# A change to a kernel

A Trainium2 kernel in Tile. Each change is traced through the code before it is run; then its result is given, and at the end why.

## The inputs

From the reference program:

~~~python
D_MODEL = 1024
BATCH = 1
SEQ = 512
DEPTH = 1
SSD_EXPAND = 2
SSD_D_INNER = SSD_EXPAND * D_MODEL
SSD_HEAD_DIM = 64
SSD_N_HEADS = SSD_D_INNER // SSD_HEAD_DIM
SSD_N_GROUPS = 4
SSD_HEADS_PER_GROUP = SSD_N_HEADS // SSD_N_GROUPS
SSD_D_STATE = 128
SSD_CONV_WIDTH = 4
SSD_CHUNK = 128
SSD_CONV_DIM = SSD_D_INNER + 2 * SSD_N_GROUPS * SSD_D_STATE
DT_MIN = 1e-3
DT_MAX = 1e-1
SC_WIDTH = D_MODEL
SC_CONV_WIDTH = 3
N_BRANCHES = 2
D_FF = 2816
FFN_CONV_WIDTH = 3
EPS = 1e-6
IN_SPLIT_SIZES = (SSD_D_INNER, SSD_CONV_DIM, SSD_N_HEADS,
                  SC_WIDTH, SC_WIDTH, SC_WIDTH, N_BRANCHES * D_MODEL)
D_IN_PROJ = sum(IN_SPLIT_SIZES)
HEAD_DIM = 64
MIX_WIDTH = D_MODEL
FOURIER_WIDTH = MIX_WIDTH // 2
ATTN_WIDTH = MIX_WIDTH - FOURIER_WIDTH
N_FOURIER_GROUPS = FOURIER_WIDTH // HEAD_DIM
N_SLOTS = ATTN_WIDTH // HEAD_DIM
DILATED_CONFIGS = ((128, 1), (512, 4), (2048, 16))
N_CFG = len(DILATED_CONFIGS)
N_ATTN_HEADS = N_SLOTS * N_CFG
NORM_EPS = 1e-6
def setup_inputs(seed=0):
    out = dict(first_inputs(seed))
    for name, value in second_inputs(seed + 1).items():
        if name != "x":
            out[name + "_2"] = value
    return out
def setup_inputs(seed=0):
    import zlib
    import numpy as np
    out = dict(_drawn_inputs(seed))
    spreads = {}
    factors = {'mix_post_g': 3.247,
     'ssd_conv_b': 8.0,
     'ssd_d': 4.335,
     'ssd_norm_g': 5.893,
     'ffn_pre_g': 2.853,
     'ffn_post_g': 3.795,
     'ffn_conv_b': 6.899,
     'norm_w_2': 6.819,
     'q_norm_w_2': 8.0,
     'k_norm_w_2': 8.0}
    for name, (base, spread) in spreads.items():
        noise = np.random.default_rng([zlib.crc32(name.encode()), seed]).standard_normal(out[name].shape)
        drawn = base * np.exp(spread * noise) if base else spread * noise
        out[name] = __import__('jax').numpy.asarray(drawn.astype(out[name].dtype))
    for name, factor in factors.items():
        out[name] = (out[name] * factor).astype(out[name].dtype)
    return out
~~~

## The kernel

This version passes the check below. Parts that the changes do not touch are left out, as marked.

~~~python
from contextlib import ExitStack
import concourse.bass as bass
import concourse.tile as tile
from concourse import mybir
from concourse._compat import with_exitstack
F32 = mybir.dt.float32
F32R = mybir.dt.float32r
I32 = mybir.dt.int32
AF = mybir.ActivationFunctionType
ALU = mybir.AluOpType
AX = mybir.AxisListType
S = 512
D = 1024
EPS = 1e-6
DI = 2048
NH = 32
DFF = 2816
KFF = DFF // 128
O_XBC = 2048
O_DT = 5120
O_SC = 5152
O_GT = 8224
@with_exitstack
def hybrid_fourier_attention_kernel(ctx: ExitStack, tc: tile.TileContext, A: dict, out: bass.AP):
# ... lines 25 to 28 left out
    cst = ctx.enter_context(tc.tile_pool(name="cst", bufs=1))
    wp = ctx.enter_context(tc.tile_pool(name="wp", bufs=2))
    hp = ctx.enter_context(tc.tile_pool(name="hp", bufs=1))
    pp = ctx.enter_context(tc.tile_pool(name="pp", bufs=2, space=bass.MemoryType.PSUM))
    sp = ctx.enter_context(tc.tile_pool(name="sp", bufs=4))
    def psum(tag):
        return pp.tile([128, 512], F32, tag=tag, bufs=4 if tag == "mm" else 2, name=tag)
    def mm(ps, l, r, start, stop):
        nc.tensor.matmul(ps, l, r, start=start, stop=stop)
    def mm3(ps, a, b, start=True, stop=True):
        mm(ps, a[0], b[0], start, False)
        mm(ps, a[0], b[1], False, False)
        mm(ps, a[1], b[0], False, stop)
    def act(o, i, f=AF.Copy, **kw):
        return nc.scalar.activation(out=o, in_=i, func=f, **kw)
    def tt(o, a, b, op):
        return nc.vector.tensor_tensor(out=o, in0=a, in1=b, op=op)
    def ts(o, a, s1, op0, s2=None, op1=None):
        if op1 is None:
            nc.vector.tensor_scalar(out=o, in0=a, scalar1=s1, scalar2=None, op0=op0)
        else:
            nc.vector.tensor_scalar(out=o, in0=a, scalar1=s1, scalar2=s2, op0=op0, op1=op1)
    def stt(o, a, s, b, op0, op1):
        nc.vector.scalar_tensor_tensor(out=o, in0=a, scalar=s, in1=b, op0=op0, op1=op1)
    MUL, ADD, SUB = ALU.mult, ALU.add, ALU.subtract
    ALL = slice(None)
    def split(src, h, l, scale=None):
        if scale is None:
            return act(h, src), tt(l, src, h.bitcast(F32), SUB)
        else:
            act(h, src, scale=scale)
            stt(l, src, scale, h.bitcast(F32), MUL, SUB)
    def cut(p, *ix):
        return tuple(t[ix] for t in p)
    def pair(pool, shape, tag, bufs=1):
        return (pool.tile(shape, F32R, tag=tag + "h", name=tag + "h", bufs=bufs),
                pool.tile(shape, F32R, tag=tag + "l", name=tag + "l", bufs=bufs))
    def rsqrt(v, w):
        t = lambda nm, dt=F32: sp.tile([128, w], dt, tag=f"rs_{nm}{w}", name=nm, bufs=4 if w == 1 else 1)
        y0 = t("y0", I32)
        ts(y0, v.bitcast(I32), -0.5, MUL, float(0x5F3759DF), ADD)
        y = y0.bitcast(F32)
        for last in (False, True):
            a, z, p = t("a"), t("z"), t("p")
            if w == 1:
                stt(z, y, v, y, MUL, MUL)
            else:
                tt(a, y, y, MUL)
                tt(z, a, v, MUL)
            yn = t("y1" if last else "ym")
            if last:
                ts(p, z, -0.5, MUL, 1.5, ADD)
                tt(yn, p, y, MUL)
            else:
                r = t("r")
                ts(p, z, 0.375, MUL, -1.25, ADD)
                tt(r, p, z, MUL)
                stt(yn, r, 1.875, y, ADD, MUL)
            y = yn
        return y
    def rrms(ss, n, w):
        v = sp.tile([128, w], F32, tag=f"rs_v{w}", name="v", bufs=4 if w == 1 else 1)
        ts(v, ss, 1.0 / n, MUL, EPS, ADD)
        return rsqrt(v, w)
    def rrms2(sa, sb):
        t = lambda nm: sp.tile([128, 1], F32, tag=f"rr_{nm}", name=nm)
        e, v, q, y, z, p, r = (t(n) for n in "evqyzpr")
        ts(e, sa, D * EPS, ADD)
        act(q, sb, AF.Sqrt, bias=e)
        tt(v, sb, e, ADD)
        nc.vector.reciprocal(out=y, in_=q)
        stt(z, y, v, y, MUL, MUL)
        ts(p, z, -0.5 * D ** 0.5, MUL, 1.5 * D ** 0.5, ADD)
        tt(r, p, y, MUL)
        return r
    def wraw(w, c0, nc_, k0, nk):
        raw = wp.tile([128, nk, nc_], F32, tag="wr", name="wr")
        nc.sync.dma_start(
            out=raw, in_=w[k0 * 128:(k0 + nk) * 128, c0:c0 + nc_].rearrange("(k p) c -> p k c", p=128))
        return raw
    def wsub(raw):
        sh = [128, raw.shape[1], raw.shape[2]]
        h = wp.tile(sh, F32R, tag="wh", name="wh", bufs=4)
        l = wp.tile(sh, F32R, tag="wl", name="wl", bufs=4)
        split(raw, h, l)
        return (h, l)
    def proj_n(ps, wc, hT, sl=ALL, k0=0):
        nk = wc[0].shape[1]
        for k in range(nk):
            mm3(ps, cut(wc, ALL, k), cut(hT, ALL, k0 + k, sl), k == 0, k == nk - 1)
    def units_n(w, c0, n, hT, fin, k0=0, nk=8, l0=0, tag="mm"):
        box = {}
        per = min(2048 // (nk * 128), n)
        def unit(i):
            if i % per == 0:
                box["raw"] = wraw(w, c0 + i * 128, min(per, n - i) * 128, k0, nk)
            o = (i % per) * 128
            wc = wsub(box["raw"][:, :, o:o + 128])
            ps = psum(tag)
            proj_n(ps, wc, hT, k0=l0)
            fin(i, ps)
        return [lambda i=i: unit(i) for i in range(n)]
    def units_s(w, c0, lhs, fin, first=None, late=None):
        box = {}
        wd = 256 if first else 512
        per = 1024 // wd
        def unit(o, st):
            if st == 0 and o == 0 and first:
                box["w"] = first
            elif st == 0:
                raws = [wraw(w, c0 + o, wd, k0, 2 * per) for k0 in range(0, 8, 2 * per)]
                with after(late):
                    box["w"] = [wsub(r[:, i:i + per]) for r in raws for i in (0, per)]
            ps = psum("mm")
            for k in range(8):
                mm3(ps[:, 0:wd], cut(lhs, ALL, k, slice(st * 128, st * 128 + 128)), cut(box["w"][k // per], ALL, k % per),
                    k == 0, k == 7)
            fin(slice(o, o + wd), st, ps[:, 0:wd])
        return [lambda o=o, st=st: unit(o, st) for o in range(0, 512, wd) for st in range(4)]
    def after(ins):
        stack = ExitStack()
        for i in ins or []:
            stack.enter_context(tc.issue_after(i))
        return stack
    def weave(main, side):
        done = 0
        for i, m in enumerate(main):
            m()
            upto = (i + 1) * len(side) // len(main)
            while done < upto:
                side[done]()
                done += 1
        for f in side[done:]:
            f()
    ident = cst.tile([128, 128], F32, name="ident")
    nc.sync.dma_start(out=ident, in_=A["ident"])
    ones = cst.tile([128, 128], F32, name="ones")
    nc.vector.memset(ones, 1.0)
    NCA, NCB, NCC, NCD = 120, 120, 88, 88
    cols = cst.tile([128, NCA + NCB + NCC + NCD], F32, name="cols")
    def v128(ap):
        return ap.rearrange("(t p) -> t p", p=128)
    def load_cols(parts, c0, n):
        st = sp.tile([128, 128], F32, tag="colst", name="colst", bufs=2)
        r = 0
        for ap, cnt in parts:
            nc.sync.dma_start(out=st[r:r + cnt, :], in_=ap)
            r += cnt
        ps = psum("tr")
        nc.tensor.transpose(ps[:, 0:n], st[0:n, :], ident[0:n, 0:n])
        nc.vector.tensor_copy(cols[:, c0:c0 + n], ps[:, 0:n])
    C_MG, C_AB, C_SCW, C_SG, C_QW, C_KW = 0, 8, 56, 80, 96, 108
    C_CW = NCA
    C_CB = C_CW + 96
    C_FW = NCA + NCB
    C_FW2 = NCA + NCB + NCC
    C_FB = C_FW2 + 44
    def col(i, n=1):
        return cols[:, i:i + n]
    hT = (hp.tile([128, 8, S], F32R, tag="hh", name="hh"), hp.tile([128, 8, S], F32R, tag="hl", name="hl"))
    c_col = cst.tile([128, 8], F32, name="c_col")
    sds = ExitStack()
    sd = sds.enter_context(tc.tile_pool(name="sd", bufs=1))
    start = ExitStack()
    s0 = start.enter_context(tc.tile_pool(name="s0", bufs=1))
    crow = s0.tile([8, 128], F32, name="crow")
    nc.sync.dma_start(out=crow, in_=A["c"].rearrange("o (t p) -> (o t) p", p=128))
    cps = psum("tr")
    nc.tensor.transpose(cps[:, 0:8], crow, ident[0:8, 0:8])
    act(c_col, cps[:, 0:8], AF.Silu)
    xt = []
    for st in range(4):
        t = s0.tile([128, D], F32, tag=f"x{st}", name=f"x{st}")
        nc.sync.dma_start(out=t, in_=x_d[st * 128:(st + 1) * 128, :])
        xt.append(t)
    load_cols(
        [(v128(A["mix_pre_g"][0]), 8), (v128(A["ada_b"][0]), 48),
         (A["sc_conv_w"][0].rearrange("k (t p) -> (k t) p", p=128), 24),
         (v128(A["ssd_norm_g"][0]), 16), (A["q_norm_w_2"].rearrange("(t h) d -> t (h d)", h=2), 12),
         (A["k_norm_w_2"].rearrange("(t h) d -> t (h d)", h=2), 12)], 0, NCA)
    def silu_c(k):
        return c_col[:, k:k + 1]
    for st in range(4):
        sq = s0.tile([128, D], F32, tag="sq", name="sq")
        ss = sp.tile([128, 1], F32, tag="ss", name="ss")
        act(sq, xt[st], AF.Square, accum_out=ss)
        r = rrms(ss, D, 1)
        act(xt[st], xt[st], scale=r)
    sc_segs = [O_SC + D, O_SC + 2 * D, O_SC]
    pss = [psum("mm") for _ in range(4)] + [psum("aux") for _ in range(2)]
    mod = sp.tile([128, 16], F32, tag="mod", name="mod", bufs=1)
    w0 = []
    def mod_k(k):
        raw_a = s0.tile([128, 8, 256], F32, tag="adar", name="adar", bufs=3)
        for i, c0 in ((0, D), (1, 0)):
            nc.sync.dma_start(
                out=raw_a[:, :, i * 128:(i + 1) * 128],
                in_=ada_w[:, c0 + k * 128:c0 + (k + 1) * 128].rearrange("(k p) c -> p k c", p=128))
        raw_w = s0.tile([128, 768], F32, tag="w0r", name="w0r", bufs=3)
        for i, c0 in enumerate(sc_segs):
            nc.sync.dma_start(out=raw_w[:, i * 256:(i + 1) * 256], in_=w_in[k * 128:(k + 1) * 128, c0:c0 + 256])
        pt = psum("tr")
        for st in range(4):
            nc.tensor.transpose(pt[:, st * 128:(st + 1) * 128], xt[st][:, k * 128:(k + 1) * 128], ident)
        acc = s0.tile([128, 256], F32, tag="ada", name="acc0", bufs=2)
        ts(acc, raw_a[:, 0, :], silu_c(0), MUL)
        for j in range(1, 8):
            stt(acc, raw_a[:, j, :], silu_c(j), acc, MUL, ADD)
        ps = psum("tr")
        mm(ps[:, 0:1], acc[:, 0:128], ones[:, 0:1], True, True)
        mm(ps[:, 1:2], acc[:, 128:256], ones[:, 0:1], True, True)
        t1 = sp.tile([128, 1], F32, tag="t1", name="t1")
        ts(t1, ps[:, 0:1], col(C_AB + 8 + k), ADD, 1.0, ADD)
        tt(mod[:, 2 * k:2 * k + 1], t1, col(C_MG + k), MUL)
        tt(mod[:, 2 * k + 1:2 * k + 2], ps[:, 1:2], col(C_AB + k), ADD)
        hf = s0.tile([128, S], F32, tag="hf", name="hf", bufs=2)
        act(hf, pt, AF.Identity, scale=mod[:, 2 * k:2 * k + 1], bias=mod[:, 2 * k + 1:2 * k + 2])
        split(hf, hT[0][:, k, :], hT[1][:, k, :])
        wc = pair(s0, [128, 768], "w0", 3)
        split(raw_w, *wc)
        w0.append(wc)
    def proj_k(k):
        for i, ps in enumerate(pss):
            mm3(ps, cut(w0[k], ALL, slice(i * 128, i * 128 + 128)), cut(hT, ALL, k), k == 0, k == 7)
    mod_k(0)
    for k in range(8):
        if k < 7:
            mod_k(k + 1)
        proj_k(k)
    start.close()
    scs = ExitStack()
    scp = scs.enter_context(tc.tile_pool(name="scp", bufs=2, side="right", reuse_waits="tile"))
    scT = pair(scp, [128, 8, S], "scT")
    load_cols([(A["ssd_conv_w"][0].rearrange("k (t p) -> (k t) p", p=128), 96), (v128(A["ssd_conv_b"][0]), 24)],
              NCA, NCB)
    load_cols([(A["ffn_conv_w"][0, 0:2].rearrange("k (t p) -> (k t) p", p=128), 88)], NCA + NCB, NCC)
    load_cols([(v128(A["ffn_conv_w"][0, 2]), 44), (v128(A["ffn_conv_b"][0]), 44)], NCA + NCB + NCC, NCD)
    wqk = cst.tile([128, 24], F32, name="wqk")
    act(wqk[:, 0:12], col(C_QW, 12), scale=0.125)
    nc.vector.tensor_copy(wqk[:, 12:24], col(C_KW, 12))
    ymix_d = tc.dram_tile([D, S], F32, name="ymix_d")
    gate_d = tc.dram_tile([D, S], F32, name="gate_d")
    mod_d = tc.dram_tile([4, D], F32, name="mod_d")
    arow_d = tc.dram_tile([1, 128 * 128], F32, name="arow_d")
    def sc_tile(j, cs, ph, pb):
        t = scp.tile([128, S], F32, tag="sct", name="sct")
        tt(t, ph, cs, MUL)
        a = scp.tile([128, S], F32, tag="sca", name="sca")
        act(a, t, scale=col(C_SCW + 16 + j))
        stt(a[:, 1:], t[:, :S - 1], col(C_SCW + 8 + j), a[:, 1:], MUL, ADD)
        stt(a[:, 2:], t[:, :S - 2], col(C_SCW + j), a[:, 2:], MUL, ADD)
        tt(a, pb, a, MUL)
        split(a, scT[0][:, j, :], scT[1][:, j, :])
    def sc_evac(pc):
        cs = scp.tile([128, S], F32, tag="cs", name="cs", bufs=3)
        act(cs, pc)
        return cs
# ... lines 286 to 289 left out
    for jp in range(1, 4):
        def fc(i, ps):
            box["c", i] = sc_evac(ps)
        def fh(i, ps):
            box["h", i] = ps
        def fb(i, ps, jp=jp):
            sc_tile(jp * 2 + i, box["c", i], box["h", i], ps)
        main += units_n(w_in, O_SC + D + jp * 256, 2, hT, fc)
        main += units_n(w_in, O_SC + 2 * D + jp * 256, 2, hT, fh)
        main += units_n(w_in, O_SC + jp * 256, 2, hT, fb)
    for jp in range(4):
        def fg(i, ps):
            t2 = scp.tile([128, S], F32, tag="cs", name="t2", bufs=3)
            act(t2, ps, AF.Tanh, scale=0.5)
            box["g", i] = t2
        def fy(i, ps, jp=jp):
            ym = scp.tile([128, S], F32, tag="sct", name="ym")
            stt(ym, box["g", i], 1.0, ps, ADD, MUL)
            r0 = (jp * 2 + i) * 128
            nc.sync.dma_start(out=ymix_d[r0:r0 + 128, :], in_=ym)
        main += units_n(w_in, O_GT + D + jp * 256, 2, hT, fg)
        main += units_n(A["w_sc_out"][0], jp * 256, 2, scT, fy)
    adas = ExitStack()
    adp = adas.enter_context(tc.tile_pool(name="adp", bufs=1, reuse_waits="tile"))
    one_r = adp.tile([128, 1], F32R, name="one_r")
    act(one_r, ones[:, 0:1])
    def ada_row(r, part, half, gain, one):
        c0 = part * D + half * 512
        sl = slice(half * 512, half * 512 + 512)
        acc = adp.tile([128, 512], F32, tag="ada", name="acc1", bufs=2)
        for k0 in (0, 4):
            raw = adp.tile([128, 4, 512], F32, tag="adr", name="adr", bufs=2)
            nc.sync.dma_start(
                out=raw, in_=ada_w[k0 * 128:(k0 + 4) * 128, c0:c0 + 512].rearrange("(k p) c -> p k c", p=128))
            for k in range(4):
                if k0 + k == 0:
                    ts(acc, raw[:, 0, :], silu_c(0), MUL)
                else:
                    stt(acc, raw[:, k, :], silu_c(k0 + k), acc, MUL, ADD)
        row = adp.tile([1, 2, 512], F32, tag="row", name="row")
        nc.sync.dma_start(out=row[:, 0, :], in_=A["ada_b"][:, c0:c0 + 512])
        if gain is not None:
            nc.sync.dma_start(out=row[:, 1, :], in_=gain[:, sl])
        ps = psum("aux")
        parts = pair(adp, [128, 512], "ads")
        split(acc, *parts)
        for i in range(2):
            mm(ps[0:1, :], one_r, parts[i], i == 0, i == 1)
        tt(row[:, 0, :], ps[0:1, :], row[:, 0, :], ADD)
        if gain is not None:
            stt(row[:, 0, :], row[:, 0, :], 1.0 if one else 0.0, row[:, 1, :], ADD, MUL)
        nc.sync.dma_start(out=mod_d[r:r + 1, sl], in_=row[:, 0, :])
    side = []
    for r, (part, gain, one) in enumerate(
            ((2, A["mix_post_g"], False), (3, None, False), (4, A["ffn_pre_g"], True), (5, A["ffn_post_g"], False))):
        for half in range(2):
            side.append(lambda r=r, part=part, half=half, gain=gain, one=one: ada_row(r, part, half, gain, one))
    triu = sd.tile([128, 128], F32, name="triu")
    dbc = sd.tile([128, NH], F32, name="dbc")
    N1 = lambda nm: sd.tile([128, 128], F32, name=nm)
    dt, acs, dcs, eac, cdk = (N1(n) for n in ("dt", "acs", "dcs", "eac", "cdk"))
    def dt_all(i, pdt):
# ... lines 352 to 354 left out
        dtb = dtp.tile([32, 1], F32, name="dtb")
        nc.sync.dma_start(out=dtb, in_=A["ssd_dt_bias"].rearrange("o h -> h o"))
        alog = dtp.tile([128, NH], F32, name="alog")
        nc.sync.dma_start(out=alog, in_=A["ssd_a_log"].broadcast_to([128, NH]))
        dtT = dtp.tile([32, S], F32, name="dtT")
        ts(dtT, pdt[0:32, :], dtb, ADD)
        pt = psum("tr")
        for c in range(4):
            nc.tensor.transpose(pt[:, c * 32:(c + 1) * 32], dtT[:, c * 128:(c + 1) * 128], ident[0:32, 0:32])
        ptv = pt[:, 0:128]
        N2 = lambda nm: dtp.tile([128, 128], F32, name=nm)
        rl, nx, e, den, tq, t2, pl, adt, arow, alast = (
            N2(n) for n in ("rl", "nx", "sp_e", "den", "tq", "tq2", "pl", "adt", "arow", "alast"))
        ts(rl, ptv, 0.0, ALU.max)
        ts(nx, ptv, 0.0, ALU.min)
        stt(nx, nx, 2.0, ptv, MUL, SUB)
        act(e, nx, AF.Exp)
        ts(den, e, 2.0, ADD)
        nc.vector.reciprocal(out=den, in_=den)
        tt(tq, e, den, MUL)
        tt(t2, tq, tq, MUL)
        ts(pl, t2, 1.0 / 17, MUL, 1.0 / 15, ADD)
        for n in (13, 11, 9, 7, 5, 3, 1):
            tt(pl, pl, t2, MUL)
            ts(pl, pl, 1.0 / n, ADD)
        tt(pl, pl, tq, MUL)
        stt(dt, pl, 2.0, rl, MUL, ADD)
        ea = dtp.tile([128, NH], F32, name="ea")
        act(ea, alog, AF.Exp)
        v3 = lambda t: t.rearrange("p (c h) -> p c h", c=4)
        tt(v3(adt), v3(dt), ea.unsqueeze(1).to_broadcast([128, 4, NH]), MUL)
        ts(adt, adt, -1.0, MUL)
        pa = psum("tr")
        mm(pa[:, 0:128], triu, adt, True, True)
        mm(pa[:, 128:256], ones, adt, True, True)
        mm(pa[:, 256:384], adt, triu, True, True)
        nc.vector.tensor_copy(acs, pa[:, 0:128])
        nc.vector.tensor_copy(alast, pa[:, 128:256])
        nc.vector.tensor_copy(arow, pa[:, 256:384])
        nc.sync.dma_start(out=arow_d.rearrange("o (r l) -> (o r) l", l=128), in_=arow)
        tt(dcs, alast, acs, SUB)
        act(dcs, dcs, AF.Exp)
        act(eac, acs, AF.Exp)
        act(cdk, alast, AF.Exp)
    main += units_n(w_in, O_DT, 1, hT, dt_all)
    weave(main[:6], [])
    weave(main[6:-3], side)
# ... lines 402 to 406 left out
    accp = acc_s.enter_context(tc.tile_pool(name="accp", bufs=1, side="right", reuse_waits="tile"))
    yacc = accp.tile([128, 8, S], F32, name="yacc")
    ssd = ExitStack()
    s1 = ssd.enter_context(tc.tile_pool(name="s1", bufs=1, reuse_waits="tile"))
    def hb(t, c, g):
        return t[:, c * 32 + g * 8:c * 32 + g * 8 + 8].unsqueeze(2).to_broadcast([128, 8, 64])
    def h8(t):
        return t.rearrange("p (h d) -> p h d", h=8)
    def conv_silu(ps, t, a):
        act(a, ps, AF.Identity, scale=col(C_CW + 72 + t), bias=col(C_CB + t))
        for j in (1, 2, 3):
            stt(a[:, j:], ps[:, :S - j], col(C_CW + (3 - j) * 24 + t), a[:, j:], MUL, ADD)
        act(a, a, AF.Silu)
        return a
    def transposes(src):
        ps = psum("tr")
        for c in range(4):
            nc.tensor.transpose(ps[:, c * 128:(c + 1) * 128], src[:, c * 128:(c + 1) * 128], ident)
        return ps
    G = [dict() for _ in range(4)]
    def xs_units(g):
        def fin(i, ps):
            if i == 0:
                G[g]["xs"] = s1.tile([128, 4, 512], F32, tag="xs", name="xs", bufs=2)
            a = conv_silu(ps, g * 4 + i, s1.tile([128, S], F32, tag="cv", name="cv", bufs=3))
            act(G[g]["xs"][:, :, i * 128:(i + 1) * 128], transposes(a).rearrange("p (c n) -> p c n", c=4))
        return units_n(w_in, O_XBC + g * 512, 4, hT, fin)
    def bc_units(g):
        def fb(i, ps):
            bT = conv_silu(ps, 16 + g, s1.tile([128, S], F32, tag="bT", name="bT", bufs=2))
            G[g]["B"] = bT
            G[g]["Bn"] = pair(s1, [128, S], "Bn")
            split(transposes(bT), *G[g]["Bn"])
        def fc(i, ps):
            G[g]["C"] = conv_silu(ps, 20 + g, s1.tile([128, S], F32, tag="cT", name="cT", bufs=1))
            G[g]["Cp"] = pair(s1, [128, S], "Cp")
            split(G[g]["C"], *G[g]["Cp"])
        return units_n(w_in, O_XBC + DI + g * 128, 1, hT, fb) + units_n(w_in, O_XBC + DI + 512 + g * 128, 1, hT, fc)
    def z_units(g):
        def fin(sl, st, ps):
            z = s1.tile([128, 512], F32, tag="z", name="z", bufs=5)
            act(z, ps, AF.Silu)
            G[g].setdefault("z", []).append(z)
        return units_s(w_in, g * 512, hT, fin)
    def ssd_steps(g):
        q = G[g]
        st_ = {}
        def scores():
            ps = psum("aux")
            for c in range(4):
                sl = slice(c * 128, (c + 1) * 128)
                mm(ps[:, sl], q["B"][:, sl], q["C"][:, sl], True, True)
            q["scm"] = s1.tile([128, 4, 128], F32, tag="scm", name="scm")
            tt(q["scm"], ps.rearrange("p (c l) -> p c l", c=4), triu.unsqueeze(1).to_broadcast([128, 4, 128]), MUL)
            q["ss"] = sp.tile([128, 4], F32, tag="ss4", name="ss4", bufs=2)
        def prep(c):
            m = s1.tile([128, 8, 128], F32, tag="m", name="m", bufs=2)
            r0 = (c * 32 + g * 8) * 128
            nc.sync.dma_start(out=m.rearrange("p h l -> p (h l)"), in_=arow_d[:, r0:r0 + 1024].broadcast_to([128, 1024]))
            for h in range(8):
                ci = c * 32 + g * 8 + h
                ts(m[:, h, :], m[:, h, :], acs[:, ci:ci + 1], SUB, 0.0, ALU.min)
            act(m, m, AF.Exp)
            tt(m, m, q["scm"][:, c, :].unsqueeze(1).to_broadcast([128, 8, 128]), MUL)
            xd = s1.tile([128, 512], F32, tag="xd", name="xd", bufs=2)
            tt(h8(xd), h8(q["xs"][:, c, :]), hb(dt, c, g), MUL)
            st_[c] = m, xd
        def states(c):
            xdd = s1.tile([128, 512], F32, tag="xdd", name="xdd")
            tt(h8(xdd), h8(st_[c][1]), hb(dcs, c, g), MUL)
            pst = psum("aux")
            xp = pair(s1, [128, 512], "xp")
            split(xdd, *xp)
            mm3(pst, cut(q["Bn"], ALL, slice(c * 128, (c + 1) * 128)), xp)
            new = s1.tile([128, 512], F32, tag="state", name="state", bufs=2)
            if c == 0:
                act(new, pst)
            else:
                tt(h8(new), h8(st_["state"]), hb(cdk, c, g), MUL)
                tt(new, pst, new, ADD)
            st_["new"] = new
            st_["np"] = pair(s1, [128, 512], "np", 2)
            split(new, *st_["np"])
        def out_y(c):
            m, xd = st_[c]
            yd = psum("aux")
            for h in range(8):
                hs = slice(h * 64, h * 64 + 64)
                mm(yd[:, hs], m[:, h, :], xd[:, hs], True, True)
            y = s1.tile([128, 512], F32, tag="y", name="y", bufs=2)
            tt(h8(y), h8(q["xs"][:, c, :]), dbc[:, g * 8:g * 8 + 8].unsqueeze(2).to_broadcast([128, 8, 64]), MUL)
            tt(y, yd, y, ADD)
            if c:
                yo = psum("aux")
                mm3(yo, cut(q["Cp"], ALL, slice(c * 128, (c + 1) * 128)), st_["sp"])
                yt = s1.tile([128, 512], F32, tag="yt", name="yt")
                tt(h8(yt), h8(yo), hb(eac, c, g), MUL)
                tt(y, y, yt, ADD)
            z = q["z"][c]
            tt(z, y, z, MUL)
            act(y, z, AF.Square, accum_out=q["ss"][:, c:c + 1])
            st_["state"], st_["sp"] = st_.get("new"), st_.get("np")
        def norm():
            r = rrms(q["ss"], 512, 4)
            for c in range(4):
                ts(q["z"][c], q["z"][c], r[:, c:c + 1], MUL)
            q["yT"] = pair(accp, [128, 4, S], "yT")
        def out_t(i):
            pt = psum("tr")
            for c in range(4):
                nc.tensor.transpose(pt[:, c * 128:(c + 1) * 128], q["z"][c][:, i * 128:(i + 1) * 128], ident)
            split(pt, q["yT"][0][:, i, :], q["yT"][1][:, i, :], col(C_SG + g * 4 + i))
        steps = [scores, lambda: prep(0)]
        for c in range(4):
            if c < 3:
                steps += [lambda c=c: prep(c + 1), lambda c=c: states(c)]
            steps.append(lambda c=c: out_y(c))
        steps.append(norm)
        steps += [lambda i=i: out_t(i) for i in range(4)]
        return steps
    def so_units(g):
        def fin(n, ps):
            if g == 0:
                act(yacc[:, n, :], ps)
            else:
                tt(yacc[:, n, :], ps, yacc[:, n, :], ADD)
        box = {}
        def unit(n):
            if n % 4 == 0:
                box["raw"] = wraw(A["w_ssd_out"][0], n * 128, 512, g * 4, 4)
            if n % 2 == 0:
                o = (n % 4) * 128
                box["w"] = wsub(box["raw"][:, :, o:o + 256])
            ps = psum("mm")
            for k in range(4):
                mm3(ps, cut(box["w"], ALL, k, slice((n % 2) * 128, (n % 2) * 128 + 128)), cut(G[g]["yT"], ALL, k),
                    k == 0, k == 3)
            fin(n, ps)
        return [lambda n=n: unit(n) for n in range(8)]
    def gate_units(n0, nn):
        def fin(n, ps):
            t1 = s1.tile([128, S], F32, tag="cv", name="t1g", bufs=3)
            act(t1, ps, AF.Tanh, scale=0.5)
            nc.sync.dma_start(out=gate_d[(n0 + n) * 128:(n0 + n + 1) * 128, :], in_=t1)
        return units_n(w_in, O_GT + n0 * 128, nn, hT, fin)
    for f in xs_units(0) + bc_units(0):
        f()
    weave(z_units(0), [])
    for g in range(4):
        main = so_units(g - 1) if g else gate_units(0, 2)
        main = main + (xs_units(g + 1) + bc_units(g + 1) if g < 3 else gate_units(2, 6))
        weave(main, ssd_steps(g))
        if g < 3:
# ... lines 560 to 563 left out
    gr = grs.enter_context(tc.tile_pool(name="gr", bufs=1, reuse_waits="tile"))
    def row_tile(pool, ap, nm):
        t = pool.tile([128, D], F32, tag=nm, name=nm, bufs=1)
        nc.sync.dma_start(out=t, in_=ap.broadcast_to([128, D]))
        return t
    mixs = ExitStack()
    mp = mixs.enter_context(tc.tile_pool(name="mp", bufs=2, reuse_waits="tile"))
    gg1 = row_tile(mp, mod_d[0:1, :], "gg1")
    sh2, a2 = (row_tile(mp, mod_d[i:i + 1, :], nm) for i, nm in ((1, "sh2"), (2, "a2")))
    mixT = pair(mp, [128, 8, S], "mixT")
    f1 = [mp.tile([128, 512], F32, tag=f"f{st}", name=f"f{st}", bufs=1) for st in range(4)]
    po = [psum("mm") for _ in range(4)]
    box = {}
    for n in range(8):
# ... lines 578 to 584 left out
        t1 = mp.tile([128, S], F32, tag="t1", name="t1r")
        nc.sync.dma_start(out=t1, in_=gate_d[n * 128:(n + 1) * 128, :])
        ym = mp.tile([128, S], F32, tag="ym", name="ymr")
        nc.sync.dma_start(out=ym, in_=ymix_d[n * 128:(n + 1) * 128, :])
        py = psum("aux")
# ... lines 590 to 592 left out
        tt(yacc[:, n, :], py, yacc[:, n, :], ADD)
        stt(t1, t1, 1.0, yacc[:, n, :], ADD, MUL)
        tt(t1, t1, ym, ADD)
        split(t1, mixT[0][:, n, :], mixT[1][:, n, :], 0.5)
        for st in range(4):
            mm3(po[st], cut(mixT, ALL, n, slice(st * 128, st * 128 + 128)), cut(box["v"], ALL, n % 2), n == 0, n == 7)
# ... lines 599 to 603 left out
    def new_hT(nm):
        return (hp.tile([128, 8, S], F32R, tag="hh", name=nm + "h"), hp.tile([128, 8, S], F32R, tag="hl", name=nm + "l"))
    def second_half(op, W, k0, lhs, f, part, load, gg, store, a, b, dst, ahead):
        nk = len(lhs)
        pss = [psum("aux" if st < 2 else "mm") for st in range(4)]
        pre, xrs, ends = [], [], []
        for st in range(4):
            xr = op.tile([128, D], F32, tag="xr", name="xr", bufs=3)
            load(xr, st)
            xrs.append(xr)
            ss = op.tile([128, 2], F32, tag=f"ss{st}", name=f"ss{st}")
            q = op.tile([128, 512], F32, tag="q", name="q")
            act(q, f[st], AF.Square, accum_out=ss[:, 0:1])
            tt(f[st], f[st], gg[:, 0:512], MUL)
            pre.append(ss)
        def go(w, st, k):
            mm3(pss[st], cut(lhs[k], ALL, slice(st * 128, st * 128 + 128)), w, k == 0, k == nk - 1)
# ... lines 621 to 631 left out
        for st in range(4):
            for k in range(8):
                go(cut(ws[k // 2], ALL, k % 2), st, lead + k)
            xr, ps, ss = xrs[st], pss[st], pre[st]
            if part is not None:
                tt(part[st], ps, part[st], ADD)
                ps = part[st]
            q = op.tile([128, 512], F32, tag="q", name="q")
            act(q, ps, AF.Square, accum_out=ss[:, 1:2])
            t = op.tile([128, 512], F32, tag="t", name="t")
            tt(t, ps, gg[:, 512:1024], MUL)
            r = rrms2(ss[:, 0:1], ss[:, 1:2])
            s3 = sp.tile([128, 2], F32, tag="s3", name="s3")
            xa = op.tile([128, D], F32, tag="xa", name="xa")
            for h, src in ((0, f[st]), (1, t)):
                sl = slice(h * 512, h * 512 + 512)
                stt(xr[:, sl], src, r, xr[:, sl], MUL, ADD)
                act(q, xr[:, sl], AF.Square, accum_out=s3[:, h:h + 1])
                tt(xa[:, sl], xr[:, sl], a[:, sl], MUL)
            store(xr, st)
            r = rrms2(s3[:, 0:1], s3[:, 1:2])
            sc = slice(st * 128, (st + 1) * 128)
            for h in range(2):
                sl = slice(h * 512, h * 512 + 512)
                if b is None:
                    ts(xa[:, sl], xa[:, sl], r, MUL)
                else:
                    stt(xa[:, sl], xa[:, sl], r, b[:, sl], MUL, ADD)
                pt = psum("tr")
                for k in range(4):
                    c = (h * 4 + k) * 128
                    nc.tensor.transpose(pt[:, k * 128:(k + 1) * 128], xa[:, c:c + 128], ident)
                last = split(pt.rearrange("p (k s) -> p k s", k=4), dst[0][:, h * 4:h * 4 + 4, sc], dst[1][:, h * 4:h * 4 + 4, sc])
            ends.append([i.ins for i in last])
        return ends
    h2T = new_hT("h2")
    fws = ExitStack()
    fw = fws.enter_context(tc.tile_pool(name="fw", bufs=1, side="right", reuse_waits="tile"))
    wcs0 = {}
    w_up, w_down = A["w_up"][0], A["w_down"][0]
    def ffn_ahead():
        for i, c0 in enumerate((0, DFF)):
            raw = wraw(w_up, c0, 256, 0, 8)
            for j in range(2):
                wcs0[i, j] = pair(fw, [128, 8, 128], f"w{i}{j}")
                split(raw[:, :, j * 128:(j + 1) * 128], *wcs0[i, j])
    with tc.tile_pool(name="op1", bufs=1, side="right", reuse_waits="tile") as op:
        ends = second_half(op, A["w_o"][0], 0, [cut(mixT, ALL, k) for k in range(8)], f1, None,
                    lambda t, st: nc.sync.dma_start(out=t, in_=x_d[st * 128:(st + 1) * 128, :]), gg1,
                    lambda t, st: nc.sync.dma_start(out=x1_d[st * 128:(st + 1) * 128, :], in_=t), a2, sh2, h2T, ffn_ahead)
    mixs.close()
    ff = ExitStack()
    fp = ff.enter_context(tc.tile_pool(name="fp", bufs=2, reuse_waits="tile"))
    part = [[fp.tile([128, 512], F32, tag=f"pt{st}{h}", name=f"pt{st}{h}", bufs=1) for st in range(4)] for h in range(2)]
    def conv3(ps, t, nm):
        a = fp.tile([128, S], F32, tag=nm, name=nm)
        act(a, ps, AF.Identity, scale=col(C_FW2 + t), bias=col(C_FB + t))
        stt(a[:, 1:], ps[:, :S - 1], col(C_FW + 44 + t), a[:, 1:], MUL, ADD)
        stt(a[:, 2:], ps[:, :S - 2], col(C_FW + t), a[:, 2:], MUL, ADD)
        return a
    def perm(t):
        return t.rearrange("p (i a b) -> p b a i", a=4, b=4)
    def bai(t):
        return t.rearrange("p (b a i) -> p b a i", a=4, b=4)
# ... lines 696 to 698 left out
    KA = 12
    def ffn_pair(n, pg, pv):
        ga = conv3(pg, n, "ga")
        act(ga, ga, AF.Silu)
        va = conv3(pv, KFF + n, "va")
        tt(ga, ga, va, MUL)
        f = pair(fp, [128, S], "fT", KA)
        act(bai(f[0]), perm(ga))
        tt(bai(f[1]), perm(ga), bai(f[0].bitcast(F32)), SUB)
        fT.append(f)
    for jp in range(KFF // 2):
        order = ((0, 0), (0, 1), (1, 0), (1, 1))
        ps = {}
# ... lines 712 to 723 left out
        for o in order:
            ps[o] = psum("mm")
            with after(ends[3] if jp == 1 else None):
                w = wsub(raws[o[0]][:, :, o[1] * 128:o[1] * 128 + 128])
            proj_n(ps[o], w, h2T)
            if o[0]:
                ffn_pair(jp * 2 + o[1], ps[0, o[1]], ps[o])
        if jp * 2 + 2 == KA:
            for half in range(2):
# ... lines 733 to 742 left out
                for st in range(4):
                    if st % 2:
                        act(part[half][st], pss[st])
                    else:
                        nc.vector.tensor_copy(part[half][st], pss[st])
    pss = [psum("mm") for _ in range(4)]
    for kt in range(KA, KFF, 2):
# ... lines 750 to 760 left out
    def load_x1(t, b):
        v = x1_d.rearrange("(i a b) d -> b a i d", a=4, b=4)
        for a in range(4):
            nc.sync.dma_start(out=t[a * 32:(a + 1) * 32, :], in_=v[b, a])
    qws = ExitStack()
    qw = qws.enter_context(tc.tile_pool(name="qw", bufs=1, side="right", reuse_waits="tile"))
    wq0 = []
    def q_ahead():
        raw = wraw(A["w_in_2"], 1024, 256, 0, 8)
        for j in range(2):
            wq0.append(pair(qw, [128, 4, 256], f"wq{j}"))
            split(raw[:, j * 4:j * 4 + 4], *wq0[j])
    with tc.tile_pool(name="op2", bufs=1, side="right", reuse_waits="tile") as op:
        ends = second_half(op, w_down, KA, fT[KA:], part[0], part[1], load_x1, gg2,
                    lambda t, st: nc.sync.dma_start(out=x2_d[st * 128:(st + 1) * 128, :], in_=t), nw, None, hnT, q_ahead)
    ff.close()
    grs.close()
    w2 = A["w_in_2"]
    a0 = ctx.enter_context(tc.tile_pool(name="a0", bufs=1, reuse_waits="tile"))
    aqs = ExitStack()
    aq = aqs.enter_context(tc.tile_pool(name="aq", bufs=1, reuse_waits="tile"))
    ff32 = a0.tile([128, 4, S], F32, name="ff32")
    stat = [a0.tile([128, 4, 2, 4, 2], F32, name=f"st{c}") for c in range(3)]
    st0 = a0.tile([128, 4, 4, 4], F32, name="st0p")
# ... lines 785 to 788 left out
    def qk_units(c, n, cell):
        nm = "qk"[n]
        def fin(sl, st, ps):
            h0, nh = sl.start // 64, (sl.stop - sl.start) // 64
            if h0 == 0:
                if st == 0:
                    cell["n" + nm] = []
                    cell["s" + nm] = a0.tile([128, 32], F32, tag="ssq", name="ssq", bufs=2)
                cell["n" + nm].append(aq.tile([128, 512], F32, tag="qn", name="qn" + nm, bufs=8))
            act(cell["n" + nm][st][:, sl], ps)
            sq = aq.tile([128, 512], F32, tag="sq", name="sq", bufs=2)
            act(sq[:, sl], ps, AF.Square)
            o = st * 8 + h0
            nc.vector.tensor_reduce(out=cell["s" + nm][:, o:o + nh], in_=sq[:, sl].rearrange("p (h d) -> p h d", h=nh), axis=AX.X, op=ADD)
        kw = dict(first=wq0, late=ends[3]) if c == n == 0 else {}
        return units_s(w2, 1024 + n * 1536 + c * 512, hnT, fin, **kw)
    def qk_steps(c, n, cell):
        nm = "qk"[n]
        def norm():
            r = rrms(cell["s" + nm], 64, 32)
            for st in range(4):
                t = cell["n" + nm][st]
                tt(h8(t), h8(t), r[:, st * 8:st * 8 + 8].unsqueeze(2).to_broadcast([128, 8, 64]), MUL)
            cell[nm] = []
        def tr(p):
            pt = psum("tr")
            for st in range(4):
                nc.tensor.transpose(pt[:, st * 128:(st + 1) * 128], cell["n" + nm][st][:, p * 128:(p + 1) * 128], ident)
            d = aq.tile([128, S], F32, tag=f"{nm}T", name=f"{nm}T", bufs=6)
            w = wqk[:, n * 12 + c * 4 + p:n * 12 + c * 4 + p + 1]
            if c == 0:
                act(perm(d), bai(pt), scale=w)
            else:
                act(d, pt, scale=w)
            cell[nm].append(d)
        return [norm] + [lambda p=p: tr(p) for p in range(4)]
    def v_units(c, cell):
        def fin(sl, st, ps):
            if st == 0:
                if c == 0:
                    cell["vt"] = [aq.tile([128, 512], F32, tag="qn", name="vt", bufs=8) for _ in range(4)]
                else:
                    cell["v"] = av.tile([128, 5, 512], F32, tag="v", name="v", bufs=2)
            act(cell["vt"][st] if c == 0 else cell["v"][:, st, :], ps)
            if c == 0:
# ... lines 834 to 836 left out
                if st == 3:
                    v = cell["v"] = av.tile([128, 5, 512], F32, tag="v", name="v", bufs=2)
# ... lines 839 to 844 left out
    def attn_steps(c, cell):
        W = 256 if c == 0 else 128
        nb = 512 // W
        box = {}
        def bank(p, e, b0):
            h, r0 = 2 * p + e, e * 64
            if b0 == 0 and e == 0:
                box["bias"] = av.tile([128, 2 * W], F32, tag="bias", name="bias", bufs=2)
# ... lines 853 to 856 left out
            P_ = av.tile([128, 512], F32, tag="P", name="P", bufs=4)
# ... lines 858 to 879 left out
        def turn(p, e, b0):
            P_ = box.pop((p, e, b0))
            PT = av.tile([128, 512], F32, tag="PT", name="PT", bufs=2)
# ... lines 883 to 893 left out
        def pv(p, b0):
            v, po = cell["v"], box["po", p]
            PT = [turn(p, e, b0) for e in range(2)]
            n = W // 128
            for j in range(nb):
                b = b0 + j
                for i in range(n):
                    pc = (j * n + i) * 128
                    for e in range(2):
                        h = 2 * p + e
                        mm(po[e * 64:e * 64 + 64, b * 128:b * 128 + 128], v[:, b + i, h * 64:h * 64 + 64],
                           PT[e][:, pc:pc + 128], i == 0, i == n - 1)
        def fin(p):
            o = av.tile([128, 512], F32, tag="o", name="o", bufs=2)
            if c == 0:
                act(bai(o), perm(box["po", p]))
            else:
                act(o, box["po", p])
            if c < 2:
                nc.sync.dma_start(out=o_d[c, p], in_=o)
            else:
                cell["o", p] = o
        def stats(p):
            nc.sync.dma_start(out=s0_d[p].rearrange("(b q) (s e) -> q s b e", b=4, s=2), in_=stat[0][:, p])
            v = s0_d[p].rearrange("(i a b) j -> a i b j", a=4, b=4)
            for a in range(4):
                nc.sync.dma_start(out=st0[a * 32:(a + 1) * 32, p], in_=v[a])
# ... lines 921 to 940 left out
    def weights(p):
        f3 = lambda nm: a0.tile([128, 4, 2], F32, tag=nm, name=nm, bufs=2)
# ... lines 943 to 946 left out
        ws = a0.tile([128, 3, 4, 2], F32, tag="wc", name="wc", bufs=2)
# ... lines 948 to 955 left out
        wn = a0.tile([128, 2, 3, 4], F32, tag="wn", name="wn", bufs=2)
        for c in range(3):
            tt(wn[:, :, c, :].rearrange("p e b -> p b e"), ws[:, c], den, MUL)
        pt = psum("tr")
        nc.tensor.transpose(pt[0:24, 0:128], wn.rearrange("p e c b -> p (e c b)"), ident)
        wr = a0.tile([24, 128], F32, tag="wrow", name="wrow", bufs=2)
        nc.vector.tensor_copy(wr, pt[0:24, 0:128])
        nc.sync.dma_start(out=w_d[p], in_=wr)
        t = wb[p] = av.tile([128, 3, 512], F32, tag="wb", name="wb")
# ... lines 965 to 967 left out
    def combine(p):
        os_ = []
        for c in range(2):
            o = av.tile([128, 512], F32, tag=f"ol{c}", name=f"ol{c}")
# ... lines 972 to 980 left out
        yT2[4 + p] = tuple(aq.tile([128, S], F32R, tag=nm + "T", name="ya" + nm, bufs=6) for nm in "qk")
# ... lines 982 to 984 left out
    fo = fos.enter_context(tc.tile_pool(name="fo", bufs=1, reuse_waits="tile"))
    H = 258
    fbox = {}
    def fourier_tables():
        dft = fo.tile([64, 128], F32, name="dft")
        nc.sync.dma_start(out=dft, in_=A["dft_c"])
        wfo = fo.tile([64, 8, 64], F32, name="wfo")
        nc.sync.dma_start(out=wfo, in_=A["w_fourier_2"].rearrange("g c d -> c g d"))
        tb = fo.tile([128, 2, 2, H], F32, name="tb")
        nc.sync.dma_start(out=tb, in_=A["dft_s"].rearrange("(k p) t h -> p t k h", p=128))
        alt = fo.tile([1, H], F32, name="alt")
        nc.sync.dma_start(out=alt, in_=A["dft_alt"])
        mf = fo.tile([128, 4, 2, 128], F32, name="mf")
        nc.gpsimd.memset(mf, 0.0)
        for t in range(2):
# ... lines 1000 to 1003 left out
            od = fo.tile([64, 4, 64], F32, tag="od", name="od", bufs=2)
# ... lines 1005 to 1007 left out
    def fourier_fold(i, ps):
        un = fo.tile([128, S], F32, tag="un", name="un", bufs=2)
        act(perm(un), bai(ps))
        ue = fo.tile([128, 384], F32, tag="ue", name="ue", bufs=2)
        uo = fo.tile([128, 256], F32, tag="uo", name="uo", bufs=2)
        rev = un[:, 511:256:-1]
        tt(ue[:, 1:256], un[:, 1:256], rev, ADD)
        tt(uo[:, 1:256], un[:, 1:256], rev, SUB)
        nc.gpsimd.memset(uo[:, 0:1], 0.0)
        nc.vector.tensor_copy(ue[:, 0:1], un[:, 0:1])
        nc.vector.tensor_copy(ue[:, 256:384], un[:, 256:384])
        fbox[i] = (ue, uo)
    def fourier_steps(i):
        def ch():
# ... lines 1022 to 1028 left out
            ve = fo.tile([128, 384], F32, tag="ve", name="ve", bufs=1)
            vo = fo.tile([128, 256], F32, tag="vo", name="vo", bufs=1)
# ... lines 1031 to 1033 left out
        def sq():
# ... lines 1035 to 1042 left out
            o = fo.tile([128, H], F32, tag="fo_o", name="fo_o", bufs=1)
# ... lines 1044 to 1058 left out
    av = aqs.enter_context(tc.tile_pool(name="av", bufs=1, reuse_waits="tile"))
    yp = ctx.enter_context(tc.tile_pool(name="yp", bufs=1, side="right", reuse_waits="tile"))
# ... lines 1061 to 1069 left out
    def silu2(o, ps):
        act(o, ps, AF.Tanh, scale=0.5)
        stt(o, o, 1.0, ps, ADD, MUL)
    def fg(i, ps):
        g = yp.tile([128, S], F32, tag="gs", name="gs", bufs=4)
        silu2(g, ps)
        yT2["g", i] = g
    def ff_(i, ps):
        g = yp.tile([128, S], F32, tag="gf", name="gf", bufs=1)
        silu2(g, ps)
        tt(bai(g), bai(g), perm(ff32[:, i, :]), MUL)
        yT2[i] = tuple(aq.tile([128, S], F32R, tag="qn", name="yf", bufs=8) for _ in range(2))
        split(g, *yT2[i], 0.5)
    weave(units_n(w2, 5632, 4, hnT, fg) + units_n(w2, 512, 4, hnT, ff_), attn_steps(2, cells[2]))
    op = ctx.enter_context(tc.tile_pool(name="op3", bufs=1, side="right", reuse_waits="tile"))
    ov = out.rearrange("o (i a b) d -> b a (o i) d", a=4, b=4)
    for half in range(2):
        raws = [wraw(A["w_out_2"], half * 512, 512, k0, 4) for k0 in (0, 4)]
        wcs = [wsub(raws[k // 2][:, (k % 2) * 2:(k % 2) * 2 + 2]) for k in range(4)]
        for st in range(4):
# ... lines 1090 to 1092 left out
            xr = op.tile([128, 512], F32, tag="xo", name="xo", bufs=2)
# ... lines 1094 to 1121 left out
        bias = [np.where(ok, -s * np.abs(rel) * dil, -1e30) for s in slope]
        t[f"bias{c}"] = np.concatenate(bias, 1).astype(np.float32)
    return t
_INS = ["x", "c", "ada_w", "ada_b", "mix_pre_g", "mix_post_g", "w_in", "ssd_conv_w", "ssd_conv_b",
# ... lines 1126 to 1128 left out
def kernel(**inputs):
# ... lines 1130 to 1136 left out
    for name, a in given.items():
        arrays[f"in_{name}_dram"] = a
        args[name] = nc.dram_tensor(f"in_{name}_dram", a.shape, mybir.dt.from_np(a.dtype), kind="ExternalInput").ap()
    o = nc.dram_tensor("out_0_dram", (1, S, D), F32, kind="ExternalOutput").ap()
# ... lines 1141 to 1145 left out
~~~

## The check

Each version is built for the chip and then run in the instruction-level simulator with its race detector on. The run must end, and the outputs must be finite and agree with the reference within bounds. A version can fail by a data race, a semaphore race, a deadlock, NaN or inf, wrong values, a read of memory that it has not written, or a refusal by the build. The simulator fills memory that was never written with NaN and refuses most reads of bytes that still belong to an earlier tile. Tile gives a tile its slot at its first write; tiles of one tag take their slots in the order in which the code first writes them, while other ready work may be reordered; a deadlock over slots is found when the kernel is built.

## Change 1, to the kernel above

~~~diff
--- before.py
+++ after.py
@@ -93,7 +93,10 @@
     def rrms2(sa, sb):
         t = lambda nm: sp.tile([128, 1], F32, tag=f"rr_{nm}", name=nm)
         e, v, q, y, z, p, r = (t(n) for n in "evqyzpr")
-        ts(e, sa, D * EPS, ADD)
+        if sa is None:
+            nc.vector.memset(e, D * EPS)
+        else:
+            ts(e, sa, D * EPS, ADD)
         act(q, sb, AF.Sqrt, bias=e)
         tt(v, sb, e, ADD)
         nc.vector.reciprocal(out=y, in_=q)
@@ -206,13 +209,15 @@
          (A["sc_conv_w"][0].rearrange("k (t p) -> (k t) p", p=128), 24),
          (v128(A["ssd_norm_g"][0]), 16), (A["q_norm_w_2"].rearrange("(t h) d -> t (h d)", h=2), 12),
          (A["k_norm_w_2"].rearrange("(t h) d -> t (h d)", h=2), 12)], 0, NCA)
+    ab1 = sp.tile([128, 8], F32, tag="ab1", name="ab1", bufs=1)
+    ts(ab1, col(C_AB + 8, 8), 1.0, ADD)
     def silu_c(k):
         return c_col[:, k:k + 1]
     for st in range(4):
         sq = s0.tile([128, D], F32, tag="sq", name="sq")
         ss = sp.tile([128, 1], F32, tag="ss", name="ss")
         act(sq, xt[st], AF.Square, accum_out=ss)
-        r = rrms(ss, D, 1)
+        r = rrms2(None, ss)
         act(xt[st], xt[st], scale=r)
     sc_segs = [O_SC + D, O_SC + 2 * D, O_SC]
     pss = [psum("mm") for _ in range(4)] + [psum("aux") for _ in range(2)]
@@ -227,33 +232,53 @@
         raw_w = s0.tile([128, 768], F32, tag="w0r", name="w0r", bufs=3)
         for i, c0 in enumerate(sc_segs):
             nc.sync.dma_start(out=raw_w[:, i * 256:(i + 1) * 256], in_=w_in[k * 128:(k + 1) * 128, c0:c0 + 256])
+        wc = pair(s0, [128, 768], "w0", 3)
+        act(wc[0], raw_w)
+        nc.gpsimd.tensor_tensor(out=wc[1], in0=raw_w, in1=wc[0].bitcast(F32), op=SUB)
+        w0.append(wc)
         pt = psum("tr")
         for st in range(4):
             nc.tensor.transpose(pt[:, st * 128:(st + 1) * 128], xt[st][:, k * 128:(k + 1) * 128], ident)
-        acc = s0.tile([128, 256], F32, tag="ada", name="acc0", bufs=2)
-        ts(acc, raw_a[:, 0, :], silu_c(0), MUL)
-        for j in range(1, 8):
-            stt(acc, raw_a[:, j, :], silu_c(j), acc, MUL, ADD)
+        np_ = 4 if k == 0 else 0
         ps = psum("tr")
-        mm(ps[:, 0:1], acc[:, 0:128], ones[:, 0:1], True, True)
-        mm(ps[:, 1:2], acc[:, 128:256], ones[:, 0:1], True, True)
-        t1 = sp.tile([128, 1], F32, tag="t1", name="t1")
-        ts(t1, ps[:, 0:1], col(C_AB + 8 + k), ADD, 1.0, ADD)
-        tt(mod[:, 2 * k:2 * k + 1], t1, col(C_MG + k), MUL)
-        tt(mod[:, 2 * k + 1:2 * k + 2], ps[:, 1:2], col(C_AB + k), ADD)
+        for i in range(2):
+            for j in range(np_):
+                mm(ps[:, i:i + 1], raw_a[:, j, i * 128:(i + 1) * 128], silu_c(j), j == 0, j == np_ - 1)
+        if np_ == 8:
+            ts(mod[:, 2 * k:2 * k + 1], ps[:, 0:1], ab1[:, k:k + 1], ADD, col(C_MG + k), MUL)
+            tt(mod[:, 2 * k + 1:2 * k + 2], ps[:, 1:2], col(C_AB + k), ADD)
+        else:
+            accs = [s0.tile([128, 256], F32, tag=f"ada{i}", name=f"acc{i}", bufs=2) for i in range(2)]
+            for j in range(np_, 8):
+                a = accs[j % 2]
+                if j < np_ + 2:
+                    ts(a, raw_a[:, j, :], silu_c(j), MUL)
+                else:
+                    stt(a, raw_a[:, j, :], silu_c(j), a, MUL, ADD)
+            tt(accs[0], accs[0], accs[1], ADD)
+            for i in range(2):
+                mm(ps[:, 2 + i:3 + i], accs[0][:, i * 128:(i + 1) * 128], ones[:, 0:1], True, True)
+            s_, b_ = ab1[:, k:k + 1], col(C_AB + k)
+            if np_:
+                two = sp.tile([128, 2], F32, tag="two", name="two")
+                ts(two[:, 0:1], ps[:, 0:1], s_, ADD)
+                ts(two[:, 1:2], ps[:, 1:2], b_, ADD)
+                s_, b_ = two[:, 0:1], two[:, 1:2]
+            ts(mod[:, 2 * k:2 * k + 1], ps[:, 2:3], s_, ADD, col(C_MG + k), MUL)
+            tt(mod[:, 2 * k + 1:2 * k + 2], ps[:, 3:4], b_, ADD)
+        sb = dict(scale=mod[:, 2 * k:2 * k + 1], bias=mod[:, 2 * k + 1:2 * k + 2])
+        act(hT[0][:, k, :], pt, AF.Identity, **sb)
         hf = s0.tile([128, S], F32, tag="hf", name="hf", bufs=2)
-        act(hf, pt, AF.Identity, scale=mod[:, 2 * k:2 * k + 1], bias=mod[:, 2 * k + 1:2 * k + 2])
-        split(hf, hT[0][:, k, :], hT[1][:, k, :])
-        wc = pair(s0, [128, 768], "w0", 3)
-        split(raw_w, *wc)
-        w0.append(wc)
+        act(hf, pt, AF.Identity, **sb)
+        tt(hT[1][:, k, :], hf, hT[0][:, k, :].bitcast(F32), SUB)
     def proj_k(k):
         for i, ps in enumerate(pss):
             mm3(ps, cut(w0[k], ALL, slice(i * 128, i * 128 + 128)), cut(hT, ALL, k), k == 0, k == 7)
     mod_k(0)
+    mod_k(1)
     for k in range(8):
-        if k < 7:
-            mod_k(k + 1)
+        if k < 6:
+            mod_k(k + 2)
         proj_k(k)
     start.close()
     scs = ExitStack()
~~~

### Trace

1. Hunks in order.
 - `rrms2`: when `sa is None`, `e` is set by a memset to `D * EPS`.
 - New `ab1`, [128, 8] in `sp`, is 1 plus the eight scale bias columns. The start norm calls `rrms2(None, ss)` in place of `rrms(ss, D, 1)`.
 - `mod_k`: the `w0` split moves up, its low half onto GpSimd.
 - `mod_k`: the modulation sum becomes four matmuls per column for k = 0 and two accumulators (`ada0`, `ada1`) otherwise. PSUM columns 0 to 3 of `ps` are used, and `two` is new.
 - `hT[0]` is written straight from `pt`, and `hf` is only used for the low half.
 - The loop runs two blocks ahead instead of one.

2. Does `rrms2(None, ss)` give the same scale? With e = D·EPS, `act(q, sb, AF.Sqrt, bias=e)` gives sqrt(ss + e), and v = ss + e. y = 1/q, z = y·v·y is near 1, and p = (1.5 − 0.5z)·sqrt(D). So r = sqrt(D)/sqrt(ss + D·EPS) = 1/sqrt(ss/D + EPS), the old value. One Newton step refines the table's square root. `e` is fully written by the memset before ScalarE reads it as bias. Seven [128,1] tags with four buffers serve four calls. The value agrees.

3. `ab1` reads `col(C_AB + 8, 8)`, columns 16 to 23. `load_cols` above it stacks `mix_pre_g` in 0–7 and `ada_b` in 8–55, so 16–23 are part 1 of `ada_b`. The DMA `for i, c0 in ((0, D), (1, 0))` puts part 1 in the first half of `raw_a`, so index and half match. `ab1` has a single allocation with bufs=1, so no slot has to turn over.

4. Moved split, GpSimd part: `nc.gpsimd.tensor_tensor(out=wc[1], in0=raw_w, in1=wc[0].bitcast(F32), op=SUB)`. All three operands are SBUF, 128 partitions, 768 wide. The Trainium skill's GPSIMD page says the engine has no PSUM access and runs ordinary elementwise work in fp32; no PSUM operand occurs here. The page does not speak of a float32r output on that engine; the value written is the same difference that VectorE wrote. Is `wc[0]` ready? `act(wc[0], raw_w)` writes that tile, and Tile adds the wait from the tile access. The next readers are the matmuls of `proj_k`, a tracked read. Consecutive Pool instructions here use distinct blocks, and no Pool instruction reads another's output. No race remains.

5. Matmul part, k = 0, np_ = 4. For i = 0, j = 0..3: lhsT is `raw_a[:, j, 0:128]`, [128 K, 128 M], rhs is `silu_c(j)`, [128, 1], output `ps[:, 0:1]`. `c_col[p, j]` holds silu of c[j·128 + p], and `raw_a` row (p, j) is ada_w row j·128 + p, so the sum over p is the wanted contraction. Both sides are F32.

6. Does a later start destroy column 0? i = 1 starts after the four matmuls of i = 0, then columns 2 and 3 each start and stop in one matmul. The PSUM page says `first_mm` clears bits over the whole bank and not data. Column 0 receives nothing more after i = 1 begins, and column 1 nothing after column 2 begins. TensorE matmuls complete in program order by the TensorE page, and the groups are emitted one after another in one tile, in queue order. Thus no open group loses its partial sum.

7. VectorE half for k = 0: j = 4 gives a = accs[0], `ts`; j = 5 gives accs[1], `ts`; j = 6, 7 accumulate. For k ≥ 1: j = 0, 1 initialise accs[0] and accs[1], then 2 to 7 alternate. Both are initialised before `stt` reads them. `tt(accs[0], accs[0], accs[1], ADD)` joins them, and columns 2 and 3 take the partition sums via `ones`.

8. Final affine. k = 0: two0 = ps0 + 1 + ada_b, and mod = (ps2 + two0)·gain; shift = ps3 + (ps1 + b). k = 3: mod = (ps2 + ab1[3])·gain, shift = ps3 + b. Before, it was ((ps + b) + 1)·gain: equal up to rounding. The two pointer scalars are both fp32, and each VectorE instruction has one PSUM tensor input at most. For k ≥ 1 columns 0 and 1 of `ps` are unwritten; are they read? Only `if np_:` reads them, and np_ = 0 there. The `np_ == 8` branch never runs.

9. `hT`: `act(hT[0][:, k, :], pt, AF.Identity, **sb)` rounds the affine result to float32r; `hf` repeats it in fp32, and `tt` subtracts. The old code rounded that same `hf`. Equal values. Both reads of `pt` come from ScalarE after the four transposes.

10. PSUM slots: tags "mm" (4) and "aux" (2) are held by `pss`, "tr" has 2. Each `mod_k` takes pt then ps in "tr", first written in that order. Block k + 1's pt reuses the slot of block k's pt, freed by `act(hf, ...)`, which needs `mod`, which needs block k's ps, already placed. No cycle: nothing in block k waits on block k + 1.

11. Lookahead, three-deep tags `adar`, `w0r`, `w0`. Calls: mod 0, mod 1, then mod 2, proj 0, mod 3, proj 1, ..., mod 7, proj 5, proj 6, proj 7. At mod 3 the fourth `w0` pair takes slot 0, last read by proj 0, emitted just before. At mod 7 (k = 5) the slot is that of pair 4, read by proj 4 at k = 4. Could ScalarE stall on its own later work? `act(wc[0])` of mod 3 waits on proj 0, which needs hT block 0 and `w0[0]`, both produced in mod 0. `w0[k]` is appended inside mod_k in order, so indices match. `raw_a` slot 0 at mod 3 waits on matmuls and VectorE of mod 0, already emitted. No deadlock.

12. Space: `ada` 2 × 1 KiB becomes `ada0` and `ada1`, 4 KiB: 2 KiB more, while the width-1 `rs_` tags and `t1` go from `sp`. Growth is small. `start.close()` still follows every use of `s0`, including the GpSimd reads, which precede proj 7.

13. Forecast: no fault found. The riskiest new access is the reuse of `w0` slots with two blocks of lookahead and a GpSimd writer; `proj_k(k)` standing before the next `mod_k(k + 2)`, with bufs=3, closes it. A small doubt stays on the float32r output from GpSimd. The version is expected to pass.

Verdict before the run: it passes the check (chance of passing: 88 in 100).

### Result

The version passed the check.

## Why change 1 passed

A near version read memory that it had not written, or went out of bounds:

~~~text
RuntimeError: Attempt to read data for psum tensor tr_239 (id: 12) accessed memory that's potentially conflicting with
  - tr_195 (line 35, id: 9)
~~~

From that version to this one (the hunks that bear on the fault; one other is left out):

~~~diff
--- before.py
+++ after.py
@@ -245,29 +249,35 @@
             tt(mod[:, 2 * k + 1:2 * k + 2], ps[:, 1:2], col(C_AB + k), ADD)
         else:
-            acc = s0.tile([128, 256], F32, tag="ada", name="acc0", bufs=2)
-            ts(acc, raw_a[:, np_, :], silu_c(np_), MUL)
-            for j in range(np_ + 1, 8):
-                stt(acc, raw_a[:, j, :], silu_c(j), acc, MUL, ADD)
+            accs = [s0.tile([128, 256], F32, tag=f"ada{i}", name=f"acc{i}", bufs=2) for i in range(2)]
+            for j in range(np_, 8):
+                a = accs[j % 2]
+                if j < np_ + 2:
+                    ts(a, raw_a[:, j, :], silu_c(j), MUL)
+                else:
+                    stt(a, raw_a[:, j, :], silu_c(j), a, MUL, ADD)
+            tt(accs[0], accs[0], accs[1], ADD)
             for i in range(2):
-                mm(ps[:, 2 + i:3 + i], acc[:, i * 128:(i + 1) * 128], ones[:, 0:1], True, True)
-            two = sp.tile([128, 2], F32, tag="two", name="two")
-            nc.vector.tensor_copy(two, ps[:, 0:2])
-            t1 = sp.tile([128, 1], F32, tag="t1", name="t1")
-            stt(t1, ps[:, 2:3], ab1[:, k:k + 1], two[:, 0:1], ADD, ADD)
-            tt(mod[:, 2 * k:2 * k + 1], t1, col(C_MG + k), MUL)
-            stt(mod[:, 2 * k + 1:2 * k + 2], ps[:, 3:4], col(C_AB + k), two[:, 1:2], ADD, ADD)
+                mm(ps[:, 2 + i:3 + i], accs[0][:, i * 128:(i + 1) * 128], ones[:, 0:1], True, True)
+            s_, b_ = ab1[:, k:k + 1], col(C_AB + k)
+            if np_:
+                two = sp.tile([128, 2], F32, tag="two", name="two")
+                ts(two[:, 0:1], ps[:, 0:1], s_, ADD)
+                ts(two[:, 1:2], ps[:, 1:2], b_, ADD)
+                s_, b_ = two[:, 0:1], two[:, 1:2]
+            ts(mod[:, 2 * k:2 * k + 1], ps[:, 2:3], s_, ADD, col(C_MG + k), MUL)
+            tt(mod[:, 2 * k + 1:2 * k + 2], ps[:, 3:4], b_, ADD)
+        sb = dict(scale=mod[:, 2 * k:2 * k + 1], bias=mod[:, 2 * k + 1:2 * k + 2])
+        act(hT[0][:, k, :], pt, AF.Identity, **sb)
         hf = s0.tile([128, S], F32, tag="hf", name="hf", bufs=2)
-        act(hf, pt, AF.Identity, scale=mod[:, 2 * k:2 * k + 1], bias=mod[:, 2 * k + 1:2 * k + 2])
-        split(hf, hT[0][:, k, :], hT[1][:, k, :])
-        wc = pair(s0, [128, 768], "w0", 3)
-        split(raw_w, *wc)
-        w0.append(wc)
+        act(hf, pt, AF.Identity, **sb)
+        tt(hT[1][:, k, :], hf, hT[0][:, k, :].bitcast(F32), SUB)
     def proj_k(k):
         for i, ps in enumerate(pss):
             mm3(ps, cut(w0[k], ALL, slice(i * 128, i * 128 + 128)), cut(hT, ALL, k), k == 0, k == 7)
     mod_k(0)
+    mod_k(1)
     for k in range(8):
-        if k < 7:
-            mod_k(k + 1)
+        if k < 6:
+            mod_k(k + 2)
         proj_k(k)
     start.close()
~~~

The easiest place to break was PSUM columns 0 and 1 of `ps` in blocks k ≥ 1. There `np_` is 0, so `for j in range(np_)` issues no matmul and those columns are never written; only columns 2 and 3 are.

In the passing version columns 0 and 1 are read on that branch only under `if np_:`. Otherwise `s_, b_ = ab1[:, k:k + 1], col(C_AB + k)` supplies SBUF scalars. For k = 0, `np_` is 4 and the eight matmuls write both columns before they are read.

The near version ran `nc.vector.tensor_copy(two, ps[:, 0:2])` in the `else` branch without a guard. Its line that sets `np_` is not printed. If, as in the passing version, `np_` was 0 for k ≥ 1, those blocks reached that copy and read columns nobody had written; no other read of a "tr" tile in the printed lines touches unwritten columns. The message names a read of `tr_239` against bytes of `tr_195`. Counted from 1 in the order of the `psum` calls (`cps`, the `load_cols` tile, the six of `pss`, then `pt` and `ps` per block), id 12 is likely `ps` of block 1 and id 9 `pt` of block 0. The message names neither the instruction nor the block.

The deciding rule, a read of bytes still belonging to an earlier tile, comes from the check and the message. On a chip the copy would likely add stale PSUM values into `mod` (not run).

The trace in hindsight. The forecast was right. Step 8 decided it: it asked whether columns 0 and 1 are read for k ≥ 1 and closed that with `if np_:`, the line the near run shows to matter. Step 13 ranked the `w0` slot reuse as riskiest instead. Step 1 is loose: k = 0 also uses both accumulators, for j = 4 to 7, as step 7 says. Step 10 is likely wrong that block k + 1's `pt` takes the slot of block k's `pt`: `ps` of block k is last read before `act(hf, ...)` reads `pt`, so its slot is free first, and the ids in the message fit that; its conclusion of no cycle stands. The recounts hold: column range 16 to 23, `accs` initialised at j = 4 and 5 for k = 0, the slot of pair 4 at mod 7, and 2 KiB more for `ada0` and `ada1`. The pass settles step 4's doubt about the float32r output from GpSimd for the build and simulator only. No step rested on left-out lines.

To carry over. When a trip-dependent count such as `np_` decides which PSUM columns the matmuls write, run it at zero and check that every reader of those columns sits under the same condition.
